# A change to a kernel

A Trainium2 kernel in raw Bass. Each change is traced through the code before it is run; then its result is given, and at the end why.

## The inputs

From the reference program:

~~~python
D_MODEL = 1024
BATCH = 1
SEQ = 1024
DEPTH = 2
GRID_W = 64
CTX_LEN = 256
N_EVEN = (DEPTH + 1) // 2
N_ODD = DEPTH // 2
RET_HEADS = 4
RET_DK = 128
RET_DV = 128
RET_CHUNK = 128
CONV_CH = D_MODEL // 2
CONV_WIDTH = 31
MLA_HEADS = 8
MLA_Q_LORA = D_MODEL // 2
MLA_KV_LORA = D_MODEL // 4
MLA_NOPE = 128
MLA_ROPE = 64
MLA_V = 128
MLA_QK = MLA_NOPE + MLA_ROPE
ATTN_BLOCK = 128
N_EXPERTS = 16
EC_CAPACITY_FACTOR = 2
EXPERT_FF = 1024
ROPE_BASE = 10000.0
EPS = 1e-6
A_QK = RET_HEADS * RET_DK
A_V = RET_HEADS * RET_DV
EVEN_SPLIT = (A_QK, 2 * A_QK, 2 * A_QK + A_V, 2 * A_QK + 2 * A_V, 2 * A_QK + 3 * A_V, 2 * A_QK + 3 * A_V + CONV_CH)
EVEN_IN = 2 * A_QK + 3 * A_V + 2 * CONV_CH
EVEN_MIX = A_V + CONV_CH
ODD_SPLIT = (MLA_Q_LORA, MLA_Q_LORA + MLA_KV_LORA)
ODD_IN = MLA_Q_LORA + MLA_KV_LORA + MLA_ROPE
ODD_MIX = MLA_HEADS * MLA_V
kernel_name = "hybrid_retention_conv_mla_ecmoe_dit"
~~~

The reference program's inputs, by name, type and shape:

~~~text
x: float32 [1, 1024, 1024]
c: float32 [1, 1024]
ctx: float32 [1, 256, 1024]
c_ctx: float32 [1024]
mod_w: float32 [2, 1024, 6144]
mod_b: float32 [2, 6144]
norm1_g: float32 [2, 1024]
norm2_g: float32 [2, 1024]
ev_w_in: float32 [1, 1024, 3584]
ret_decay_f: float32 [1, 4]
ret_decay_b: float32 [1, 4]
ret_gn_g: float32 [1, 512]
conv_w: float32 [1, 31, 512]
conv_b: float32 [1, 512]
conv_ln_g: float32 [1, 512]
conv_ln_b: float32 [1, 512]
ev_w_out: float32 [1, 1024, 1024]
od_w_in: float32 [1, 1024, 832]
mla_q_a_g: float32 [1, 512]
mla_kv_a_g: float32 [1, 256]
mla_w_uq: float32 [1, 512, 1536]
mla_w_ukv: float32 [1, 256, 2048]
mla_qk_g_q: float32 [1, 192]
mla_qk_g_k: float32 [1, 192]
od_w_out: float32 [1, 1024, 1024]
router_w: float32 [2, 1024, 16]
moe_w_gate: float32 [2, 16, 1024, 1024]
moe_w_up: float32 [2, 16, 1024, 1024]
moe_w_down: float32 [2, 16, 1024, 1024]
~~~

## The kernel

This version passes the check below. Parts that the changes do not touch are left out, as marked.

~~~python
from contextlib import ExitStack
import concourse.bass as bass
from concourse import mybir
F32 = mybir.dt.float32
F32R = mybir.dt.float32r
U32 = mybir.dt.uint32
ALU = mybir.AluOpType
ACT = mybir.ActivationFunctionType
AX = mybir.AxisListType
P = 128
D = 1024
KD = D // P
SEQ = 1024
CTX = 256
XT = SEQ // P
CT = CTX // P
NT = XT + CT
TOK = SEQ + CTX
HALF = D // 2
# ... lines 20 to 24 left out
HEADS = 4
# ... lines 26 to 28 left out
UX0 = PADT
UC0 = SEQ + 2 * PADT
UW = TOK + 3 * PADT
# ... lines 32 to 39 stand in the diff
QKD = NOPE + ROPE
QL = 512
KVL = 256
KEYT = NT
NE = 16
FF = 1024
FB = FF // P
CAPX = 2 * SEQ // NE
CAPC = 2 * CTX // NE
PW = KD * 256
PIECE = KD * 512
PIECES = 6
HALVES = 2 * PIECES
RING = 4
ORDER = [(i, b) for i in range(4) for b in range(2)] + [(4, 0), (5, 0), (4, 1), (5, 1)]
TAKEN = [2, 4, 6, 8, 11, 12]
WOUT = KD * D
class Signals:
# ... lines 58 to 63 left out
    def pair(self, name):
        return [self(name + "0"), self(name + "1")]
# ... lines 66 to 68 left out
def tiles_of(nc, st, stage):
    def tile(name, shape, dt=F32):
        return st.enter_context(nc.sbuf_tensor(stage + "_" + name, shape, dt))
# ... lines 72 to 80 left out
def rows(dram, t, n=P):
    return dram[bass.ds(t * P, n), :]
# ... lines 83 to 107 left out
def transpose_tile(nc, g, bank, src, blocks=range(KD)):
    for n, k in enumerate(blocks):
        last = nc.tensor.transpose(g.psum[:, bank + n // 4, (n % 4) * P:(n % 4 + 1) * P],
                                   src[:, k * P:(k + 1) * P], g.ident[:, :])
# ... lines 112 to 117 left out
def per_head(col, width, n=HEADS):
# ... lines 119 to 133 left out
class Front:
    STEPS = EVC * NT
    MODS = 40
    def __init__(self):
        order = [(2 * c + b, "w", 10 * (c - 1) + (8 if c == 1 and b == 0 else 3 if b == 0 else 9))
                 for c in range(1, EVC) for b in range(2)]
        order += [(j, "mod", NT + j) for j in range(self.MODS)]
        order.sort(key=lambda p: (p[2], p[1] == "mod"))
# ... lines 142 to 144 left out
        for n, kind, s in order:
# ... lines 146 to 152 left out
def is_ctx(s):
    return s % NT >= XT
# ... lines 155 to 161 stand in the diff
        sem = Signals(nc, "fr")
        f = Front()
        at = nc.sbuf_base
        arena = tile("arena", [P, 2 * NT * D])
        assert nc.sbuf_base == at + 8 * NT * D
# ... lines 167 to 174 left out
        qk, rp, turned_to = ([work[:, (2 * m + b) * HALF:(2 * m + b + 1) * HALF] for b in range(2)] for m in range(3))
        tmp = work[:, 6 * HALF:7 * HALF]
        cs = [work[:, 7 * HALF + b * 2 * HD:7 * HALF + (b + 1) * 2 * HD] for b in range(2)]
        yf = conv.y[:, :, :].rearrange("p j n -> p (j n)")
        uf = conv.u[:, :, :].rearrange("p j n -> p (j n)")
# ... lines 180 to 185 stand in the diff
        ssq, ms, rstd = ([tile(f"{n}{b}", [P, 1]) for b in range(2)] for n in ("ssq", "ms", "rstd"))
        g0_in = [sem(f"g0_in{k}") for k in range(KD)]
        raw_in, x_in, cs_in = sem.pair("raw_in"), sem.pair("x_in"), sem.pair("cs_in")
        qk_out, rp_out, turned_out = sem.pair("qk_out"), sem.pair("rp_out"), sem.pair("turned_out")
# ... lines 190 to 194 left out
        squared, rstd_set, scaled, h_set = sem("squared"), sem("rstd_set"), sem("scaled"), sem("h_set")
        h_turned, hh_set, hl_set = sem("h_turned"), sem("hh_set"), sem("hl_set")
        hi_set, lo_set, half_free = sem("hi_set"), sem("lo_set"), sem("half_free")
# ... lines 198 to 204 stand in the diff
        def chunk(s):
            return s // NT
# ... lines 207 to 209 left out
            return 2 + s % 3
        def before(steps, s):
# ... lines 212 to 218 stand in the diff
                def load_x(t):
                    if t >= 2:
                        sp.wait_ge(scaled, t)
                    sp.dma_start(x[t % 2], rows(io["tok"], t)).then_inc(x_in[t % 2], 16)
# ... lines 223 to 230 left out
                def load_raw(i):
# ... lines 232 to 240 left out
                    else:
                        src = rows(io["mod_w"], KD + n)
                    sp.dma_start(raw[i % 2][:, :], src).then_inc(raw_in[i % 2], 16)
                def load_cs(s):
# ... lines 245 to 247 left out
                    sp.dma_start(cs[s % 2], rows(io["rope_ret"], s % NT)).then_inc(cs_in[s % 2], 16)
                def store(src, part, s, done):
                    for r in record(s % NT):
# ... lines 251 to 256 stand in the diff
                sp.wait_ge(c_zero, 2)
                load_bias(0)
# ... lines 259 to 270 left out
                for s in range(f.STEPS + 3):
# ... lines 272 to 278 left out
                    if s - 1 in RAW_STORES:
                        c = chunk(s - 1)
                        sp.wait_ge(evac, s - 2 * NT)
                        store(qk[(s - 1) % 2], {3: R_K, 4: R_V, 5: R_GF, 6: R_GB}[c], s - 1, qk_out[(s - 1) % 2])
                    if s - 2 in RP_STORES:
                        sp.wait_ge(rope, ropes(s - 2))
                        store(rp[s % 2], R_K, s - 2, rp_out[s % 2])
# ... lines 286 to 291 stand in the diff
                        n = (s - NT) // 8
                        store_mod(n)
                        if n < 5:
                            load_bias(n + 1)
                for b in range(2):
                    sp.wait_ge(qk_out[b], stored(RAW_STORES, f.STEPS - 2 + b))
# ... lines 298 to 303 stand in the diff
                nc.gpsimd.memset(sc[:, :, :], 0.0).then_inc(c_zero, 1)
                nc.gpsimd.memset(bias[:, :], 0.0).then_inc(c_zero, 1)
                nc.gpsimd.memset(g.mhalf[:, :], -0.5).then_inc(g.mhalf_set, 1)
                for j in range(4):
                    for lo, hi in ((0, UX0), (UX0 + SEQ, UC0), (UC0 + CTX, UW)):
                        nc.gpsimd.memset(conv.u[:, j, lo:hi], 0.0).then_inc(pads, 1)
# ... lines 310 to 319 left out
            def _(pe):
# ... lines 321 to 327 left out
                def turn_h(t):
                    pe.wait_ge(h_set, t + 2)
                    pe.wait_ge(hl_set, t + 1)
                    transpose_tile(nc, g, 0, h[t % 2]).then_inc(h_turned, 1)
                def products(s, b):
                    c, t = divmod(s, NT)
                    m = 2 * c + b
                    order = [(k, n) for k in range(4) for n in range(3)]
                    if s == 0:
                        order = [(k, n) for n in (0, 2, 1) for k in range(4)]
# ... lines 338 to 353 left out
                    for i, (k, n) in enumerate(order):
# ... lines 355 to 361 left out
                    elif t == NT - 1:
                        last.then_inc(half_free, 1)
                def turn(s):
                    if s >= 2:
                        pe.wait_ge(turn_copied, s - 1)
                    if s < 2 * NT:
                        pe.wait_ge(u_set, s + 1)
                        src, blocks = u[s % 2], range(2)
                    elif is_ctx(s):
                        pe.wait_ge(evac, s - 2 * NT + 1)
# ... lines 372 to 375 left out
                    transpose_tile(nc, g, 5 + s % 2, src, blocks).then_inc(turned, 1)
# ... lines 377 to 391 left out
                for n in range(2):
                    pe.wait_ge(h_set, n + 1)
# ... lines 394 to 407 left out
            def _(act):
# ... lines 409 to 428 left out
                def evacuate(s):
# ... lines 430 to 439 left out
                    if last in QK:
                        if is_ctx(last):
                            act.wait_ge(turned, last + 1)
# ... lines 443 to 447 left out
                    if c == 3:
                        nc.scalar.activation(dst, src, ACT.Copy, scale=HD ** -0.5).then_inc(evac, 1)
                    elif c < 5:
# ... lines 451 to 456 stand in the diff
                        c, t = divmod(s, NT)
                        c0 = UC0 + P * (t - XT) if t >= XT else UX0 + P * t
                        nc.scalar.copy(conv.u[:, 2 * c:2 * c + 2, c0:c0 + P],
                                       g.psum[:, 5 + s % 2, 0:256].rearrange("p (j n) -> p j n", j=2)).then_inc(turn_copied, 1)
# ... lines 461 to 470 stand in the diff
                for n in range(2):
                    act.wait_ge(spread, 3 + 2 * n)
# ... lines 473 to 480 left out
                for s in range(f.STEPS + 1):
                    if s + 2 < NT:
# ... lines 483 to 488 stand in the diff
                        high_h(s + 1)
                    for m in f.weights_at.get(s, ()):
                        high_w(m)
            @block.vector
            def _(dve):
                def first_half(n):
# ... lines 495 to 505 left out
                    nc.vector.tensor_tensor(h[0][:, c], h[0][:, c], brow[0][:, c], ALU.add).then_inc(h_set, 1)
                def first_low(n):
                    dve.wait_ge(hh_set, n + 1)
                    nc.vector.tensor_tensor(hl[0][:, 4 * n:4 * n + 4, :], g.psum[:, n, :].rearrange("p (k n) -> p k n", n=P),
                                            hh[0][:, 4 * n:4 * n + 4, :].bitcast(F32), ALU.subtract).then_inc(hl_set, 1)
# ... lines 511 to 513 left out
                def scale(t):
# ... lines 515 to 524 left out
                    nc.vector.tensor_tensor(h[b], h[b], brow[m], ALU.add).then_inc(h_set, 1)
                def low_h(t):
                    dve.wait_ge(hh_set, t + 2)
                    nc.vector.tensor_tensor(hl[t][:, :, :], g.psum[:, 0:2, :].rearrange("p a (k n) -> p (a k) n", n=P),
                                            hh[t][:, :, :].bitcast(F32), ALU.subtract).then_inc(hl_set, 1)
                def low_w(m):
                    b, _ = f.arrived("w", m)
                    dve.wait_ge(hi_set, m + 1)
                    nc.vector.tensor_tensor(wlo[m % 3][:, :, :], slot(b), whi[m % 3][:, :, :].bitcast(F32),
                                            ALU.subtract).then_inc(lo_set, 1)
                def gate_u(s):
                    dve.wait_ge(sig_set, s + 1)
                    if s >= 2:
                        dve.wait_ge(turned, s - 1)
# ... lines 539 to 547 left out
                def rotate(s):
# ... lines 549 to 552 left out
                    if last is not None:
                        dve.wait_ge(turned, last + 1)
# ... lines 555 to 558 left out
                    c = cs[b][:, 0:w].unsqueeze(1).to_broadcast([P, HEADS, w])
# ... lines 560 to 564 left out
                    for n in range(2):
                        nc.vector.tensor_tensor(tv[:, :, :, n, :], sv[:, :, :, 1 - n, :],
                                                sn[:, :, n, :].unsqueeze(1).to_broadcast([P, HEADS, 2, seg]),
                                                ALU.mult).then_inc(rope, 1)
# ... lines 569 to 574 stand in the diff
                    if n == 0:
                        dve.wait_ge(turn_copied, NT * (pair + 1))
                    w = taps[:, j * TAPS + tap:j * TAPS + tap + 1]
                    us = conv.u[:, j, tap:tap + YW]
                    if tap == 0:
                        nc.vector.tensor_scalar(conv.y[:, j, :], us, w, tapb[:, j:j + 1], ALU.mult,
                                                ALU.add).then_inc(conv_set[j], 1)
                    else:
# ... lines 583 to 588 stand in the diff
                first_low(0)
                first_low(1)
                low_w(0)
                scale(1)
                low_w(1)
                low_h(1)
                scale(2)
# ... lines 596 to 599 left out
                for s in range(f.STEPS + 1):
                    if 1 <= s <= 2 * NT:
                        gate_u(s - 1)
                    if 0 < s and s + 2 < NT:
                        scale(s + 2)
# ... lines 605 to 607 left out
                        modulated((s - NT) // 8)
                    for m in f.weights_at.get(s, ()):
# ... lines 610 to 615 stand in the diff
                                convolve(done)
                                done += 1
                assert done == 4 * TAPS
# ... lines 619 to 621 left out
def retention(nc, io, g, conv):
    with ExitStack() as st:
        tile = tiles_of(nc, st, "re")
        sem = Signals(nc, "re")
        dirs = range(2)
        TREC = 4 * HALF
        order = [[XT, XT + 1] + list(range(XT)), [XT + 1, XT] + list(reversed(range(XT)))]
        slots = [8, 9, 3, 4, 0, 7, 1, 6, 2, 5]
        assert 4 * TREC == WOUT
        rec = {t: g.ring[:, n * TREC:(n + 1) * TREC] for n, t in enumerate(slots)}
        carve = Carve(g.ring, NT * TREC)
# ... lines 633 to 645 stand in the diff
        ln = tile("ln", [P, 8])
# ... lines 647 to 659 stand in the diff
            sem("c_" + n) for n in ("cut", "turned", "stat", "root", "shift", "normed", "back", "done"))
        def second(i):
            return i == 1 or i >= 2 + XT // 2
# ... lines 663 to 666 left out
        with nc.Block() as block:
            @block.sync
            def _(sp):
                def load_rec(t):
                    sp.dma_start(rec[t], rows(io["rec_d"], t + CT)[:, 0:TREC]).then_inc(rec_in[t], 16)
                def load_gate(d, i):
                    if i >= 2:
                        sp.wait_ge(gated[d], i - 1)
# ... lines 675 to 691 stand in the diff
                sp.dma_start(g.router[:, :], io["router_w"][0]).then_inc(g.wout_in, 16)
                for i in range(NT):
                    sp.wait_ge(c_done, i + 1)
                    sp.dma_start(rows(io["mix_d"], i)[:, HALF:D], mixc[i % 2][:, :]).then_inc(mixc_out[i % 2], 16)
                    if i == 2:
                        for d in dirs:
                            sp.wait_ge(out_sum[d], 2)
                        load_wout(0)
                    if i == 7:
                        for d in dirs:
                            sp.wait_ge(out_sum[d], 7)
# ... lines 703 to 708 stand in the diff
                            t = order[d][i - 1]
                            sp.wait_ge(added[d], seconds(i - 1))
                            sp.dma_start(rows(io["mix_d"], t)[:, 0:HALF], total[t]).then_inc(total_out, 16)
                for d in dirs:
                    t = order[d][NT - 1]
                    sp.wait_ge(added[d], seconds(NT - 1))
                    sp.dma_start(rows(io["mix_d"], t)[:, 0:HALF], total[t]).then_inc(total_out, 16)
# ... lines 716 to 719 left out
            def _(pe):
                def scores(i, d):
                    r = rec[order[d][i]]
                    pe.wait_ge(rec_in[order[d][i]], 16)
                    if i:
                        pe.wait_ge(masked[d], i)
                    for h in range(HEADS):
                        last = nc.tensor.matmul(g.psum[:, d, h * P:(h + 1) * P], hs(r, h, R_KT * HALF),
                                                hs(r, h, R_QT * HALF), start=True, stop=True)
                    last.then_inc(scored[d], 1)
                def keys_values(i, d):
                    pe.wait_ge(kz_set[d], i + 1)
                    pe.wait_ge(state_set[d], i + 1)
                    for h in range(HEADS):
                        last = nc.tensor.matmul(g.psum[:, 2 + d, h * P:(h + 1) * P], hs(kz[d], h),
                                                hs(rec[order[d][i]], h, R_V * HALF), start=True, stop=True)
                    last.then_inc(kv_sum[d], 1)
# ... lines 737 to 743 stand in the diff
                    for h in range(HEADS):
                        o = g.psum[:, 4 + d, h * P:(h + 1) * P]
                        nc.tensor.matmul(o, hs(sm[d][b], h), hs(rec[order[d][i]], h, R_V * HALF), start=True, stop=False)
                        last = nc.tensor.matmul(o, hs(qx[d][b], h), hs(state[d][b], h), start=False, stop=True)
                    last.then_inc(out_sum[d], 1)
                for d in dirs:
                    scores(0, d)
                for i in range(NT):
                    if i + 1 < NT:
                        for d in dirs:
# ... lines 754 to 758 left out
                    if i + 1 < NT:
                        for d in dirs:
                            keys_values(i, d)
                    for d in dirs:
                        outputs(i, d)
                    pe.wait_ge(c_normed, i + 1)
                    if i:
                        pe.wait_ge(c_done, i)
# ... lines 767 to 782 stand in the diff
                for d in dirs:
                    m = table[:, (1 + 2 * d) * P:(2 + 2 * d) * P].unsqueeze(1).to_broadcast([P, HEADS, P])
                    nc.vector.tensor_tensor(heads_view(intra[d][:, :]), heads_view(intra[d][:, :]), m,
                                            ALU.mult).then_inc(tables_made, 1)
                dve.wait_ge(tables_made, 3)
                def mask(i, d):
                    b = i % 2
                    dve.wait_ge(scored[d], i + 1)
# ... lines 791 to 798 stand in the diff
                        dve.wait_ge(out_sum[d], i)
                    dve.wait_ge(state_set[d], i + 1)
                    for h in range(HEADS):
                        c = slice(h * P, (h + 1) * P)
                        last = nc.vector.scalar_tensor_tensor(state[d][(i + 1) % 2][:, c], state[d][i % 2][:, c],
                                                              decay[:, d * HEADS + h:d * HEADS + h + 1],
                                                              g.psum[:, 2 + d, c], ALU.mult, ALU.add)
                    last.then_inc(state_set[d], 1)
                def moments(i, d):
                    dve.wait_ge(out_sum[d], i + 1)
                    if i:
                        dve.wait_ge(root[d], 2 * i - 1)
                        dve.wait_ge(shift[d], i)
                    for h in range(HEADS):
                        nc.vector.bn_stats(stats[d][:, h, :], g.psum[:, 4 + d, h * P:(h + 1) * P]).then_inc(stat[d], 1)
                    dve.wait_ge(stat[d], 2 * HEADS * i + HEADS)
                    for h in range(HEADS):
                        nc.vector.bn_aggr(mv[d][:, h, :], stats[d][:, h, :]).then_inc(stat[d], 1)
                def shifted(i, d):
                    dve.wait_ge(root[d], 2 * i + 2)
                    if i:
                        dve.wait_ge(normed[d], i)
                    nc.vector.scalar_tensor_tensor(nm[d][:, :], mv[d][:, :, 0], -1.0, rs[d][:, :],
                                                   ALU.mult, ALU.mult).then_inc(shift[d], 1)
# ... lines 823 to 849 left out
                for d in dirs:
                    dve.wait_ge(shift[d], NT)
                    dve.wait_ge(state_set[d], NT)
                dve.wait_ge(c_shift, NT)
            @block.gpsimd
            def _(pool):
                def decayed_keys(i, d):
                    pool.wait_ge(rec_in[order[d][i]], 16)
                    if i:
                        pool.wait_ge(kv_sum[d], i)
                    nc.gpsimd.tensor_tensor(heads_view(kz[d][:, :]),
                                            heads_view(rec[order[d][i]][:, R_K * HALF:(R_K + 1) * HALF]),
                                            per_head(zeta[:, d * HEADS:(d + 1) * HEADS], HD), ALU.mult).then_inc(kz_set[d], 1)
                def gated_output(i, d):
                    b, t = i % 2, order[d][i]
                    pool.wait_ge(normed[d], i + 1)
                    pool.wait_ge(gate_in[d][b], 16 * (i // 2 + 1))
                    if not second(i):
                        nc.gpsimd.tensor_tensor(total[t], xh[d][:, :], gate[d][b], ALU.mult).then_inc(gated[d], 1)
                        return
                    nc.gpsimd.tensor_tensor(xh[d][:, :], xh[d][:, :], gate[d][b], ALU.mult).then_inc(gated[d], 1)
                    pool.wait_ge(gated[d], i + 1)
                    met = order[1 - d].index(t)
                    pool.wait_ge(gated[1 - d], met + 1)
                    nc.gpsimd.tensor_tensor(total[t], total[t], xh[d][:, :], ALU.add).then_inc(added[d], 1)
                def roots(i, d):
                    pool.wait_ge(stat[d], 2 * HEADS * (i + 1))
                    if i:
                        pool.wait_ge(root[d], 2 * i)
                    nc.gpsimd.tensor_scalar(ve[d][:, :], mv[d][:, :, 1], EPS, None, ALU.add).then_inc(root[d], 1)
                    pool.wait_ge(root[d], 2 * i + 1)
# ... lines 881 to 887 stand in the diff
                    if i:
                        gated_output(i - 1, 0)
# ... lines 890 to 897 left out
                    if i + 2 < NT:
                        for d in dirs:
# ... lines 900 to 902 left out
                    for d in dirs:
                        roots(i, d)
                for d in dirs:
# ... lines 906 to 926 stand in the diff
                        act.wait_ge(c_turned, i)
                    c0 = P * i if i < XT else YC0 + P * (i - XT)
                    nc.scalar.copy(ys[:, :].rearrange("p (j n) -> p j n", j=4), conv.y[:, :, c0:c0 + P]).then_inc(c_cut, 1)
                def normalise(i, d):
                    act.wait_ge(shift[d], i + 1)
                    if i:
                        act.wait_ge(gated[d], i)
                        if second(i - 1):
                            act.wait_ge(added[d], seconds(i - 1))
# ... lines 936 to 939 left out
                    last.then_inc(normed[d], 1)
                cut(0)
                for i in range(NT):
# ... lines 943 to 947 left out
                    nc.scalar.activation(yn[:, :], g.psum[:, 6, :], ACT.Identity, bias=cnm[:, 0:1],
                                         scale=crs[:, 0:1]).then_inc(c_normed, 1)
# ... lines 950 to 962 left out
def mixer_out(nc, io, g, layer):
# ... lines 964 to 968 left out
    with ExitStack() as st:
        tile = tiles_of(nc, st, f"mo{layer}")
        sem = Signals(nc, f"mo{layer}")
        carve = Carve(g.ring, WOUT)
# ... lines 973 to 985 left out
        shift = [tile(f"shift{s}", [P, NE]) for s in range(streams)]
        gain_in, a_made = sem("gain_in"), sem("a_made")
        x_in, mix_in, r_in = sem.pair("x_in"), sem.pair("mix_in"), sem.pair("r_in")
        x_out, h_out = sem.pair("x_out"), sem.pair("h_out")
# ... lines 990 to 996 left out
        squared, root = sem("squared"), sem("root")
        scaled, h_set = sem("scaled"), sem("h_set")
# ... lines 999 to 1017 left out
        with nc.Block(no_gpsimd_drain=True) as block:
            @block.sync
            def _(sp):
# ... lines 1021 to 1025 left out
                def load_mix(a):
                    b = a.b
                    if even:
# ... lines 1029 to 1031 left out
                        sp.dma_start(ret[b], rows(io["mix_d"], a.t)[:, 0:HALF]).then_inc(r_in[b], 16)
                    sp.wait_ge(split, a.t + 1)
                    settle(sp, g)
                    if even:
                        sp.dma_start(mix[b][:, HALF:D], rows(io["mix_d"], a.t)[:, HALF:D]).then_inc(mix_in[b], 16)
                    else:
                        sp.dma_start(mix[b], rows(io["mix_d"], a.t)).then_inc(mix_in[b], 16)
                def load_x(a):
# ... lines 1040 to 1044 left out
                    sp.dma_start(x[a.b], rows(src, a.t)).then_inc(x_in[a.b], 16)
                def step(a):
# ... lines 1047 to 1050 left out
                    sp.dma_start(rows(res, a.t), x[a.b]).then_inc(x_out[a.b], 16)
# ... lines 1052 to 1300 left out
            def _(act):
# ... lines 1302 to 1304 left out
                def high_w(n, c):
                    if even and n < 2:
                        for k in range(2 * n, 2 * n + 2):
                            last = nc.scalar.activation(wh[:, k, :], g.ring[:, k * D:(k + 1) * D], ACT.Copy,
                                                        scale=gn[:, k:k + 1])
# ... lines 1310 to 1415 left out
        self.nc, self.io, self.g, self.layer, self.ctx = nc, io, g, layer, layer == 0
# ... lines 1417 to 1419 left out
        self.both = tile("both", [P, 2, 64])
# ... lines 1421 to 1423 left out
        self.found, self.rank_set, self.turned, self.chosen, self.tabled, self.off_in = (
            sem(n) for n in ("found", "rank_set", "turned", "chosen", "tabled", "off_in"))
# ... lines 1426 to 1431 left out
        nc, g, ctx, val, idx, rank, both = self.nc, self.g, self.ctx, self.val, self.idx, self.rank, self.both
# ... lines 1433 to 1447 left out
        for m, table in enumerate((idx, val)):
# ... lines 1449 to 1496 left out
def experts(nc, io, g, layer):
# ... lines 1498 to 1500 left out
    with ExitStack() as st:
        tile = tiles_of(nc, st, f"ex{layer}")
        sem = Signals(nc, f"ex{layer}")
        whi = [tile(f"whi{n}", [P, 4, BANK], F32R) for n in range(RING)]
        wlo = [tile(f"wlo{n}", [P, 4, BANK], F32R) for n in range(RING)]
        carve = Carve(g.ring, PIECES * PIECE)
        xs, ys, h, grow = (carve(D) for n in range(4))
        xh, xl = (tile(n, [P, KD, CAPX], F32R) for n in ("xh", "xl"))
# ... lines 1509 to 1513 left out
        sil_set, h_set = sem("sil_set"), sem("h_set")
# ... lines 1515 to 1528 left out
        with nc.Block(no_gpsimd_drain=True) as block:
# ... lines 1530 to 1741 left out
            def _(dve):
# ... lines 1743 to 1748 left out
                def gated(e, i):
# ... lines 1750 to 1820 left out
class Heads:
    LAG = 2
    OF_HEAD = XT + NT
    ORDER = [0, 1, 8, 2, 9, 3, 4, 5, 6, 7]
# ... lines 1825 to 1829 left out
        self.steps = [(kind, 0, t) for t in self.ORDER for kind in "kq" if kind == "k" or t < XT]
# ... lines 1831 to 1852 left out
    def tile(self, slot):
        n = slot - KEYT
        return n if 0 <= n < self.BATCHES * KEYT else None
# ... lines 1856 to 1864 left out
def latent_attention(nc, io, g):
# ... lines 1866 to 1869 left out
    with ExitStack() as st:
        tile = tiles_of(nc, st, "la")
        sem = Signals(nc, "la")
# ... lines 1873 to 1930 left out
        squared, rstd_set, scaled, h_set = sem("squared"), sem("rstd_set"), sem("scaled"), sem("h_set")
        h_turned, hh_set, hl_set = sem("h_turned"), sem("hh_set"), sem("hl_set")
        q_sum, kv_sum, latq_out, latkv_out = sem("q_sum"), sem("kv_sum"), sem("latq_out"), sem("latkv_out")
# ... lines 1934 to 1940 left out
        scored, max_raw, max_set, exp_set, inv_set, normed = (sem(n) for n in (
            "scored", "max_raw", "max_set", "exp_set", "inv_set", "normed"))
        turned, ph_set, pl_set, summed, o_set = (sem(n) for n in ("turned", "ph_set", "pl_set", "summed", "o_set"))
        o_out = sem.pair("o_out")
        order = hd.ORDER
# ... lines 1946 to 1951 left out
        def turned_to(s):
# ... lines 1953 to 1966 left out
        with nc.Block() as block:
# ... lines 1968 to 2023 left out
            def _(pe):
# ... lines 2025 to 2085 left out
                def turn(tile):
# ... lines 2087 to 2089 left out
                    free = tile if turn_bank(tile) == turn_bank(tile - 1) else tile - 1
# ... lines 2091 to 2153 left out
            def _(act):
# ... lines 2155 to 2222 left out
                def exponents(m):
# ... lines 2224 to 2229 left out
                    nc.scalar.activation(prob[m % 8], scores(m), ACT.Exp, bias=nmax[:, 0:1],
                                         scale=hrq[m // XT % 2][:, m % XT:m % XT + 1],
# ... lines 2232 to 2290 left out
            def _(dve):
# ... lines 2292 to 2295 left out
                def scale(p):
# ... lines 2297 to 2424 left out
            def _(pool):
                def low_w(k):
                    pool.wait_ge(wh_set, k + 1)
                    nc.gpsimd.tensor_tensor(wil[:, k, :], raw_w[:, k, :], wih[:, k, :].bitcast(F32),
                                            ALU.subtract).then_inc(wlp_set, 1)
                def root(p):
# ... lines 2431 to 2526 left out
class Shared:
    def __init__(self, nc, st):
        self.nc = nc
        def tile(name, shape, dt=F32):
            return st.enter_context(nc.sbuf_tensor(name, shape, dt))
# ... lines 2532 to 2534 left out
        self.psum = st.enter_context(nc.psum_tensor("psum", [P, 8, BANK], F32))
# ... lines 2536 to 2550 left out
        self.idx_s = tile("idx_s", [P, NE], U32)
class Conv:
# ... lines 2553 to 2558 stand in the diff
        with ExitStack() as inner:
            conv = Conv(nc, inner)
            front(nc, io, g, conv)
            g.after_front()
            retention(nc, io, g, conv)
# ... lines 2564 to 2573 left out
def lay_out(inputs, np):
# ... lines 2575 to 2597 left out
    table = np.concatenate([np.maximum(i - j, 0), i >= j, np.maximum(j - i, 0), j >= i,
# ... lines 2599 to 2637 left out
    arrays, io = {}, {}
    for name, value in lay_out(inputs, np).items():
        arrays["in_" + name] = np.ascontiguousarray(value)
        io[name] = nc.dram_tensor("in_" + name, value.shape, F32, kind="ExternalInput").ap()
    for name, shape in _SCRATCH.items():
        io[name] = nc.dram_tensor(name, shape, F32, kind="Internal").ap()
# ... lines 2644 to 2647 left out
~~~

## The check

Each version is built for the chip and then run in the instruction-level simulator with its race detector on. The run must end, and the outputs must be finite and agree with the reference within bounds. A version can fail by a data race, a semaphore race, a deadlock, NaN or inf, wrong values, a read of memory that it has not written, or a refusal by the build. The simulator fills memory that was never written with NaN and refuses most reads of bytes that still belong to an earlier tile.

## Change 1, to the kernel above

~~~diff
--- before.py
+++ after.py
@@ -32,8 +32,8 @@
 YC0 = SEQ + PADT
 YW = TOK + PADT
 EVC = 7
-R_QT, R_KT, R_K, R_V, R_GF, R_GB = range(6)
-RECW = 6 * HALF
+R_QT, R_KT, R_K, R_V, R_GF, R_GB, R_QX = range(7)
+RECW = 8 * HALF
 AH = 8
 NOPE = 128
 ROPE = 64
@@ -155,7 +155,7 @@
 def ropes(s):
     return 4 * sum(1 for n in range(2 * NT, min(s, 4 * NT - 1) + 1) if not is_ctx(n))
 def stored(steps, s):
-    return 16 * sum(2 if is_ctx(n) else 1 for n in steps if n <= s and n % 2 == s % 2)
+    return 16 * len([n for n in steps if n <= s and n % 2 == s % 2])
 def front(nc, io, g, conv):
     with ExitStack() as st:
         tile = tiles_of(nc, st, "fr")
@@ -180,6 +180,12 @@
         arow, brow = ([yf[:, (2 * m + n) * D:(2 * m + n + 1) * D] for m in range(2)] for n in range(2))
         gain, gain_row, ones = yf[:, 4 * D:5 * D], arow[1][0:1, :], h[1][0:1, 0:P]
         sig, u = ([yf[:, 4 * D + (2 * m + b) * 256:4 * D + (2 * m + b + 1) * 256] for b in range(2)] for m in range(2))
+        lg, lga, zeta, decay = conv.lg, conv.lga, conv.zeta, conv.decay
+        free = 2 * YW
+        powers = yf[:, free:free + 2 * P + 2]
+        xi = [yf[:, free + 2 * P + 2 + d * HALF:free + 2 * P + 2 + (d + 1) * HALF] for d in range(2)]
+        assert 2 * D <= free and free + 2 * P + 2 + 2 * HALF <= 4 * D
+        qx = [yf[:, 4 * D + d * HALF:4 * D + (d + 1) * HALF] for d in range(2)]
         taps, tapb = tile("taps", [P, 4 * TAPS]), tile("tapb", [P, 4])
         cc, sc = tile("cc", [P, KD * 2]), tile("sc", [P, KD, 32])
         bias, row = tile("bias", [P, BANK]), tile("row", [P, BANK])
@@ -198,7 +204,11 @@
         prod, sig_set, u_set, evac = sem("prod"), sem("sig_set"), sem("u_set"), sem("evac")
         turned, turn_copied = sem("turned"), sem("turn_copied")
         rope, pads = sem("rope"), sem("pads")
+        lg_in, lga_set, logs, log_set = sem("lg_in"), sem("lga_set"), sem("logs"), sem("log_set")
+        powers_in, xi_set = sem("powers_in"), sem("xi_set")
+        qx_set, qx_out = sem("qx_set"), sem("qx_out")
         conv_set = [sem(f"conv_set{j}") for j in range(4)]
+        QUERY = range(2 * NT, 3 * NT)
         QK = range(2 * NT, 4 * NT)
         RAW_STORES = list(range(3 * NT + XT, f.STEPS))
         RP_STORES = [s for s in range(3 * NT, 4 * NT) if not is_ctx(s)]
@@ -212,7 +222,7 @@
             return max([n for n in steps if n < s and n % 2 == s % 2], default=None)
         ROPED = [s for s in QK if not is_ctx(s)]
         def record(t):
-            return [t + CT] + ([t - XT] if t >= XT else [])
+            return [t + CT]
         with nc.Block() as block:
             @block.sync
             def _(sp):
@@ -251,6 +261,7 @@
                         sp.dma_start(rows(io["rec_d"], r)[:, part * HALF:(part + 1) * HALF], src).then_inc(done, 16)
                 sp.dma_start(cc[:, :], io["cc"]).then_inc(c_in, 16)
                 sp.dma_start(gain_row, io["norm1_g"][0:1, :]).then_inc(gain_in, 16)
+                sp.dma_start(lg[:, :], io["ret_logit"].partition_broadcast(P)).then_inc(lg_in, 16)
                 sp.dma_start(g.ident[:, :], io["ident_d"]).then_inc(g.ident_in, 16)
                 for k in range(KD):
                     sp.dma_start(g0[k], rows(io["mod_w"], k)).then_inc(g0_in[k], 16)
@@ -286,6 +297,15 @@
                     if s - 2 in QK:
                         sp.wait_ge(turn_copied, s - 1)
                         store(turned_to[s % 2], R_QT if chunk(s - 2) == 2 else R_KT, s - 2, turned_out[s % 2])
+                    if s - 2 in QUERY:
+                        n = s - 2 - 2 * NT
+                        sp.wait_ge(qx_set, 2 * n + 2)
+                        for d in range(2):
+                            sp.dma_start(rows(io["rec_d"], n + CT)[:, (R_QX + d) * HALF:(R_QX + d + 1) * HALF],
+                                         qx[d]).then_inc(qx_out, 16)
+                    if s == NT + 2:
+                        sp.wait_ge(h_set, NT + 1)
+                        sp.dma_start(powers, io["ret_table"][:, 4 * P:6 * P + 2]).then_inc(powers_in, 16)
                     if s + 1 in ROPED:
                         load_cs(s + 1)
                     if s >= 2 * NT - 2 and s % 8 == 2 and s <= f.MODS + NT:
@@ -298,6 +318,7 @@
                     sp.wait_ge(rp_out[b], stored(RP_STORES, f.STEPS - 2 + b))
                     sp.wait_ge(turned_out[b], stored(QK, f.STEPS - 2 + b))
                 sp.wait_ge(mod_out, 32 * 6)
+                sp.wait_ge(qx_out, 32 * NT)
             @block.gpsimd
             def _(pool):
                 nc.gpsimd.memset(ones, 1.0).then_inc(ones_set, 1)
@@ -451,6 +472,16 @@
                         nc.scalar.copy(dst, src).then_inc(evac, 1)
                     else:
                         nc.scalar.activation(dst, src, ACT.Silu).then_inc(evac, 1)
+                def powers_made():
+                    act.wait_ge(log_set, 1)
+                    act.wait_ge(powers_in, 16)
+                    for d in range(2):
+                        for n in range(HEADS):
+                            col = lg[:, d * HEADS + n:d * HEADS + n + 1]
+                            nc.scalar.activation(xi[d][:, n * P:(n + 1) * P], powers[:, d * P:(d + 1) * P], ACT.Exp, scale=col)
+                            nc.scalar.activation(zeta[:, d * HEADS + n:d * HEADS + n + 1],
+                                                 powers[:, 2 * P + d:2 * P + d + 1], ACT.Exp, scale=col)
+                    nc.scalar.activation(decay[:, :], lg[:, :], ACT.Exp, scale=float(P)).then_inc(xi_set, 1)
                 def copy_turned(s):
                     act.wait_ge(turned, s + 1)
                     if s < 2 * NT:
@@ -461,10 +492,16 @@
                     else:
                         if s - 2 in QK:
                             act.wait_ge(turned_out[s % 2], stored(QK, s - 2))
+                        if s - 2 in QUERY:
+                            act.wait_ge(qx_set, 2 * (s - 2 - 2 * NT) + 2)
                         nc.scalar.copy(turned_to[s % 2], g.psum[:, 5 + s % 2, :]).then_inc(turn_copied, 1)
                 act.wait_ge(c_in, 16)
                 act.wait_ge(c_zero, 1)
                 nc.scalar.activation(sc[:, :, 0:2], cc[:, :].rearrange("p (k s) -> p k s", s=2), ACT.Silu).then_inc(c_silu, 1)
+                act.wait_ge(logs, 1)
+                nc.scalar.activation(lga[:, :], lga[:, :], ACT.Exp).then_inc(logs, 1)
+                act.wait_ge(logs, 4)
+                nc.scalar.activation(lga[:, :], lga[:, :], ACT.Ln).then_inc(logs, 1)
                 act.wait_ge(spread, 1)
                 nc.scalar.copy(gain, g.psum[:, 0:2, :].rearrange("p a n -> p (a n)")).then_inc(gain_set, 1)
                 square(0)
@@ -483,6 +520,8 @@
                         square(s + 2)
                     if 1 <= s:
                         evacuate(s - 1)
+                    if s == 2 * NT:
+                        powers_made()
                     if 2 <= s <= 4 * NT + 1:
                         copy_turned(s - 2)
                     if s + 1 < NT:
@@ -569,6 +608,14 @@
                     nc.vector.tensor_tensor(out, src, c, ALU.mult).then_inc(rope, 1)
                     dve.wait_ge(rope, base + 3)
                     nc.vector.tensor_tensor(out, out, t3, ALU.add).then_inc(rope, 1)
+                def queries_scaled(s):
+                    n = s - 2 * NT
+                    dve.wait_ge(turn_copied, s + 1)
+                    dve.wait_ge(xi_set, 1)
+                    if n:
+                        dve.wait_ge(qx_out, 32 * n)
+                    for d in range(2):
+                        nc.vector.tensor_tensor(qx[d], turned_to[s % 2], xi[d], ALU.mult).then_inc(qx_set, 1)
                 def convolve(n):
                     pair, n = divmod(n, 2 * TAPS)
                     tap, j = n // 2, 2 * pair + n % 2
@@ -583,6 +630,15 @@
                         dve.wait_ge(conv_set[j], tap)
                         nc.vector.scalar_tensor_tensor(conv.y[:, j, :], us, w, conv.y[:, j, :], ALU.mult,
                                                        ALU.add).then_inc(conv_set[j], 1)
+                dve.wait_ge(lg_in, 16)
+                nc.vector.tensor_scalar(lga[:, :], lg[:, :], -1.0, None, ALU.mult).then_inc(lga_set, 1)
+                dve.wait_ge(lga_set, 1)
+                nc.vector.tensor_tensor(lga[:, :], lga[:, :], lg[:, :], ALU.min).then_inc(logs, 1)
+                dve.wait_ge(logs, 2)
+                nc.vector.tensor_scalar(lga[:, :], lga[:, :], 1.0, None, ALU.add).then_inc(logs, 1)
+                nc.vector.tensor_scalar(lg[:, :], lg[:, :], 0.0, None, ALU.min).then_inc(logs, 1)
+                dve.wait_ge(logs, 5)
+                nc.vector.tensor_tensor(lg[:, :], lg[:, :], lga[:, :], ALU.subtract).then_inc(log_set, 1)
                 modulated(0)
                 first_half(0)
                 first_half(1)
@@ -610,6 +666,8 @@
                         low_w(m)
                     if s - 1 in ROPED:
                         rotate(s - 1)
+                    if s - 2 in QUERY:
+                        queries_scaled(s - 2)
                     if s >= NT + 2:
                         for n in range(3 if s < 2 * NT else 2 if s <= 4 * NT else 4):
                             if done < 4 * TAPS:
@@ -633,13 +691,12 @@
         uf = conv.u[:, :, :].rearrange("p j n -> p (j n)")
         total = [uf[:, t * HALF:(t + 1) * HALF] for t in range(NT)]
         gate = [[carve(HALF) for b in range(2)] for d in dirs]
-        intra, xi, xh, kz = ([carve(HALF) for d in dirs] for n in range(4))
+        intra, xh, kz = ([carve(HALF) for d in dirs] for n in range(3))
         sm, qx = ([[carve(HALF) if n == 0 else tile(f"qx{d}{b}", [P, HALF]) for b in range(2)] for d in dirs]
                   for n in range(2))
         state = [[tile(f"state{d}{b}", [P, HALF]) for b in range(2)] for d in dirs]
         table = tile("table", [P, 6 * P + 2])
-        lg, lga, decay = (tile(n, [P, 2 * HEADS]) for n in ("lg", "lga", "decay"))
-        zeta = tile("zeta", [P, 2 * HEADS])
+        lg, zeta, decay = conv.lg, conv.zeta, conv.decay
         stats = [tile(f"stats{d}", [P, HEADS, 6]) for d in dirs]
         mv = [tile(f"mv{d}", [P, HEADS, 2]) for d in dirs]
         ve, rs, nm = ([tile(f"{n}{d}", [P, HEADS]) for d in dirs] for n in ("ve", "rs", "nm"))
@@ -647,13 +704,13 @@
         ys, yn = tile("ys", [P, HALF]), tile("yn", [P, HALF])
         mixc = [tile(f"mixc{b}", [P, HALF]) for b in range(2)]
         cst, cmv, cve, crs, cnm = (tile(n, [P, w]) for n, w in (("cst", 6), ("cmv", 2), ("cve", 1), ("crs", 1), ("cnm", 1)))
-        table_in, lg_in, ln_in, setup, tables_made = (
-            sem(n) for n in ("table_in", "lg_in", "ln_in", "setup", "tables_made"))
+        table_in, ln_in, tables_made = (sem(n) for n in ("table_in", "ln_in", "tables_made"))
+        qx_in = [sem.pair(f"qx_in{d}") for d in dirs]
         rec_in = [sem(f"rec_in{t}") for t in range(NT)]
         gate_in = [sem.pair(f"gate_in{d}") for d in dirs]
-        scored, masked, qx_set, kz_set, kv_sum, out_sum, state_set, stat, root, shift, normed, gated, added = (
+        scored, masked, kz_set, kv_sum, out_sum, state_set, stat, root, shift, normed, gated, added = (
             [sem(f"{n}{d}") for d in dirs] for n in (
-                "scored", "masked", "qx_set", "kz_set", "kv_sum", "out_sum", "state_set", "stat", "root", "shift",
+                "scored", "masked", "kz_set", "kv_sum", "out_sum", "state_set", "stat", "root", "shift",
                 "normed", "gated", "added"))
         total_out, mixc_out = sem("total_out"), sem.pair("mixc_out")
         c_cut, c_turned, c_stat, c_root, c_shift, c_normed, c_back, c_done = (
@@ -675,17 +732,26 @@
                     c = (R_GF + d) * HALF
                     sp.dma_start(gate[d][i % 2], rows(io["rec_d"], order[d][i] + CT)[:, c:c + HALF]).then_inc(
                         gate_in[d][i % 2], 16)
+                def load_qx(d, i):
+                    if i >= 2:
+                        sp.wait_ge(out_sum[d], i - 1)
+                    c = (R_QX + d) * HALF
+                    sp.dma_start(qx[d][i % 2][:, :], rows(io["rec_d"], order[d][i] + CT)[:, c:c + HALF]).then_inc(
+                        qx_in[d][i % 2], 16)
                 def load_wout(n):
                     sp.dma_start(g.ring[:, 2 * n * TREC:2 * (n + 1) * TREC],
                                  io["ev_w_out"][:, 2 * n * TREC:2 * (n + 1) * TREC]).then_inc(g.wout_in, 16)
-                sp.dma_start(lg[:, :], io["ret_logit"].partition_broadcast(P)).then_inc(lg_in, 16)
+                load_rec(XT)
                 sp.dma_start(table[:, :], io["ret_table"]).then_inc(table_in, 16)
-                load_rec(XT)
                 load_rec(XT + 1)
+                for d in dirs:
+                    load_qx(d, 0)
                 sp.dma_start(ln[:, :], io["conv_ln"]).then_inc(ln_in, 16)
                 for i in range(2):
                     for d in dirs:
                         load_gate(d, i)
+                for d in dirs:
+                    load_qx(d, 1)
                 for i in range(2, 2 + XT // 2):
                     for d in dirs:
                         load_rec(order[d][i])
@@ -703,6 +769,7 @@
                         load_wout(1)
                     for d in dirs:
                         if i >= 1 and i + 1 < NT:
+                            load_qx(d, i + 1)
                             load_gate(d, i + 1)
                     if i and second(i - 1):
                         for d in dirs:
@@ -737,7 +804,7 @@
                 def outputs(i, d):
                     b = i % 2
                     pe.wait_ge(masked[d], i + 1)
-                    pe.wait_ge(qx_set[d], i + 1)
+                    pe.wait_ge(qx_in[d][b], 16 * (i // 2 + 1))
                     pe.wait_ge(state_set[d], i + 1)
                     if i:
                         pe.wait_ge(normed[d], i)
@@ -767,16 +834,6 @@
                     transpose_tile(nc, g, 7, yn, range(4)).then_inc(c_back, 1)
             @block.vector
             def _(dve):
-                dve.wait_ge(lg_in, 16)
-                nc.vector.tensor_scalar(lga[:, :], lg[:, :], -1.0, None, ALU.mult).then_inc(setup, 1)
-                dve.wait_ge(setup, 1)
-                nc.vector.tensor_tensor(lga[:, :], lga[:, :], lg[:, :], ALU.min).then_inc(setup, 1)
-                dve.wait_ge(setup, 3)
-                nc.vector.tensor_scalar(lga[:, :], lga[:, :], 1.0, None, ALU.add).then_inc(setup, 1)
-                dve.wait_ge(setup, 5)
-                nc.vector.tensor_scalar(lg[:, :], lg[:, :], 0.0, None, ALU.min).then_inc(setup, 1)
-                dve.wait_ge(setup, 6)
-                nc.vector.tensor_tensor(lg[:, :], lg[:, :], lga[:, :], ALU.subtract).then_inc(setup, 1)
                 for d in dirs:
                     nc.vector.memset(state[d][0][:, :], 0.0).then_inc(state_set[d], 1)
                 dve.wait_ge(tables_made, 1)
@@ -791,8 +848,6 @@
                     if i >= 2:
                         dve.wait_ge(out_sum[d], i - 1)
                     nc.vector.tensor_tensor(sm[d][b][:, :], g.psum[:, d, :], intra[d][:, :], ALU.mult).then_inc(masked[d], 1)
-                    nc.vector.tensor_tensor(qx[d][b][:, :], rec[order[d][i]][:, R_QT * HALF:(R_QT + 1) * HALF], xi[d][:, :],
-                                            ALU.mult).then_inc(qx_set[d], 1)
                 def update(i, d):
                     dve.wait_ge(kv_sum[d], i + 1)
                     if i:
@@ -881,7 +936,6 @@
                     if i:
                         pool.wait_ge(normed[d], i)
                     nc.gpsimd.tensor_tensor(rs[d][:, :], ve[d][:, :], g.mhalf[:, 0:HEADS], ALU.pow).then_inc(root[d], 1)
-                pool.wait_ge(tables_made, 3)
                 for d in dirs:
                     decayed_keys(0, d)
                 for i in range(NT):
@@ -906,21 +960,14 @@
                     gated_output(NT - 1, d)
             @block.scalar
             def _(act):
-                act.wait_ge(setup, 2)
-                nc.scalar.activation(lga[:, :], lga[:, :], ACT.Exp).then_inc(setup, 1)
-                act.wait_ge(setup, 4)
-                nc.scalar.activation(lga[:, :], lga[:, :], ACT.Ln).then_inc(setup, 1)
-                act.wait_ge(setup, 7)
                 act.wait_ge(table_in, 16)
                 for d in dirs:
                     for h in range(HEADS):
                         n = d * HEADS + h
                         col = lg[:, n:n + 1]
                         c = slice(h * P, (h + 1) * P)
-                        nc.scalar.activation(intra[d][:, c], table[:, 2 * d * P:(2 * d + 1) * P], ACT.Exp, scale=col)
-                        nc.scalar.activation(xi[d][:, c], table[:, (4 + d) * P:(5 + d) * P], ACT.Exp, scale=col)
-                        nc.scalar.activation(zeta[:, n:n + 1], table[:, 6 * P + d:6 * P + d + 1], ACT.Exp, scale=col)
-                nc.scalar.activation(decay[:, :], lg[:, :], ACT.Exp, scale=float(P)).then_inc(tables_made, 1)
+                        last = nc.scalar.activation(intra[d][:, c], table[:, 2 * d * P:(2 * d + 1) * P], ACT.Exp, scale=col)
+                last.then_inc(tables_made, 1)
                 act.wait_ge(ln_in, 16)
                 def cut(i):
                     if i:
@@ -2553,6 +2600,8 @@
     def __init__(self, nc, st):
         self.y = st.enter_context(nc.sbuf_tensor("conv_y", [P, 4, YW], F32, side="right"))
         self.u = st.enter_context(nc.sbuf_tensor("conv_u", [P, 4, UW], F32, side="right"))
+        self.lg, self.lga, self.zeta, self.decay = (
+            st.enter_context(nc.sbuf_tensor(n, [P, 2 * HEADS], F32, side="right")) for n in ("lg", "lga", "zeta", "decay"))
 def build(nc, io):
     with ExitStack() as st:
         g = Shared(nc, st)
~~~

### Trace

1. Hunks in order.
 - Constants: `R_QX = 6`, `RECW = 8 * HALF`, so a record row gains two 512-wide parts.
 - `stored` and `record`: one store per step; context tiles lose their second copy at rows `t - XT`.
 - Front views: `powers`, `xi`, `qx` laid over `yf` (conv.y); `lg, lga, zeta, decay` come from `conv`.
 - Front semaphores: `lg_in, lga_set, logs, log_set, powers_in, xi_set, qx_set, qx_out`; range `QUERY`.
 - SP: loads of `lg` and `powers`, qx stores, final wait on `qx_out`.
 - ACT: `powers_made`, the Exp/Ln pair, an extra wait in `copy_turned`.
 - DVE: the log-sigmoid prologue and `queries_scaled`.
 - Retention: qx is loaded (`qx_in`), not computed; `xi`, `setup`, `qx_set` and the pool's `tables_made` wait go.
 - Conv: four [P, 8] tensors on the right side.

2. Geometry. NT=10, XT=8, CT=2, HALF=512, D=1024. The layout `UX0 = PADT`, `UC0 = SEQ + 2*PADT` with 31 taps gives PADT=15, so YW=1295. In `yf`, y[0] is 0..1294, y[1] 1295..2589, y[2] 2590..3884, y[3] 3885..5179. `free`=2590: powers 2590..2847, xi 2848..3871, qx 4096..5119. The assert holds: 2048 <= 2590 and 3872 <= 4096. So powers and xi lie in y[2], and qx lies in y[3]. They also cover arow[1]/brow[1] (2048..4095) and gain/sig/u (4096..5119).

3. Is arow[1]/brow[1] still read when `powers` lands? `first_half` gives two h_set, each later `scale(t)` one, so scale(9) makes 11. SP does `sp.wait_ge(h_set, NT + 1)`, which is 11, before the DMA. `powers_made` waits `powers_in`, so its xi writes follow too. Closed.

4. Are sig/u live when qx is first written? The last u is step 19, read by PE for turned=20. `queries_scaled(20)` waits `turn_copied` 21, which needs PE turned 21. Closed.

5. Log-sigmoid counters. DVE negates (lga_set 1), min (logs 1); ACT Exp (2); DVE +1 (3) and min with 0 (4); ACT Ln (5); DVE subtract (log_set). Waits are 1, 2, 4, 5, each met by exactly one set of increments. The in-place lg update is covered by logs 5. The value is min(x,0) - ln(1+exp(-|x|)), as before. ACT stops there only for DVE, which needs `lg_in`, issued early on SP. No cycle.

6. powers_made content. `powers` starts at table column 4P, so `powers[:, d*P]` is the old `(4+d)*P` and column 2P+d the old 6P+d. `xi_set` sits on the last ACT instruction; the Trainium skill gives ScalarE a strict FIFO queue. zeta and decay are next read by other engines in the retention block.

7. Query trips. First: DVE step 22, s=20, n=0, waits turn_copied 21 and xi_set, writes qx[0], qx[1], giving qx_set 2. SP step 22 waits 2 and issues two stores to `qx_out`. DVE step 23, n=1, waits 32, so both stores finished. Middle: n=5 waits 160. Last: DVE step 31, s=29, n=9 waits 288, makes qx_set 20; SP step 31 issues the last two stores, total 320. The count is exact because no later pair can be in flight when an earlier one is awaited. ACT's `copy_turned(22)` waits qx_set 2 before overwriting turned_to[0]; copy_turned(31) waits 20. That buffer is safe.

8. Does SP's new wait cause a cycle? SP at s needs DVE step s; DVE's rotate(s-1) needs load_cs(s-1), issued at SP step s-2, and turned/evac products of ACT step s or earlier. The raw-load schedule sits in lines left out; the printed lines close no cycle.

9. When does the convolution take y[2] and y[3]? `convolve` runs 3 per step for s=12..19 (24), then 2 per step. Pair 0 has 62 calls, so 38 remain: steps 20..38. At s=39 come n=62 (j=2, tap 0) and n=63 (j=3, tap 0). n=63 writes all of y[3], 3885..5179, over qx at 4096..5119.

10. xi and powers against y[2]: DVE itself reads xi, last at step 31, and before its own writes at step 39 it waits on its own later increments, `dve.wait_ge(rope, base + 3)` in `rotate` and `dve.wait_ge(conv_set[j], tap)` in `convolve`; ACT's reads of powers precede xi_set. Closed.

11. qx against y[3]: what orders DVE's n=63 write after the last two qx stores have finished reading? The waits on `qx_out` are `dve.wait_ge(qx_out, 32 * n)`, highest 288 at n=9, before those stores are issued, and `sp.wait_ge(qx_out, 32 * NT)` at the end of SP. `convolve` is wholly printed: at pair 1, n=0 it waits `turn_copied` 20, later taps wait `conv_set[j]`. Neither reaches 320.

12. Could another chain order it? From step 33 on DVE waits for cs and rp traffic that SP issued after the qx stores. Those semaphores show the completion of other DMAs. The Trainium skill's DMA page says completion is not FIFO per issuing engine: a later DMA's count says nothing of an earlier DMA on its other engines. SP itself waits for no qx_out in between, so its later issues do not carry it. ACT's extra waits in `copy_turned` are on `qx_set`, raised by DVE, not on the store's end. So the two DMA reads of qx[0], qx[1] for n=9 and the first write of y[3] at step 39 have no semaphore edge. Eight steps separate them in time, but that is distance, not order.

13. Retention qx. `load_qx(d,0)` and `(d,1)` come up front; i>=2 waits `out_sum[d]` i-1, meaning outputs(i-2) has read that buffer. outputs(i) waits `16 * (i // 2 + 1)`: i=0 16, i=5 48, i=9 80, five loads per buffer. Load i+1 is issued at SP step i, after c_done i+1, which belongs to conv tile i and not to outputs(i+1). Part of ACT's loop is left out.

14. Retention reads rows `t + CT` (2..11), parts 6 and 7; front writes rows n+CT for n=0..9, both d. The dropped copy at rows 0..1 has no printed reader. tables_made is 1 from ACT and 3 after DVE's two products; the pool's dropped wait guarded zeta, now made in front. `load_wout` waits on out_sum are kept, and DVE no longer reads rec.

15. Space: 128 bytes move to the right side in front; retention drops as much. Operands are SBUF fp32 on DVE and ACT, legal.

16. Ranking. The one fault traced is step 11's: the last query stores are still only bounded by SP's closing wait when DVE reuses their source for conv.y[3]. It would be met in the front block as an unordered read/write on SBUF under the race detector. Data values would probably be right on a normal schedule, because the DMA has long finished. The remaining doubt is whether the detector treats DMAs on one queue as finishing in order, which would supply an edge through rp_out. The forecast is a data race.

Verdict before the run: it fails with a data race (chance of passing: 27 in 100).

### Result

The version passed the check. It also gave the right result on a Trainium2 chip.

## Why change 1 passed

A near version failed with a data race:

~~~text
PsumBankConflict: PSUM bank conflict (core 0): DVE READ(psum) and the earlier Activation READ(psum) both use PSUM bank 5, partitions 0-31, and nothing orders them: the earlier instruction is Activation instruction #93 and engine DVE is only synchronized with Activation instructions through #92.
Prior Instruction I-3057 : ACT TensorCopy wait:S[fr_turned]>=21 out=[dt.float32@fr_work_set+2048:[[4096, 128], [1, 512]]] in=[dt.float32@psum_set+2560:[[4096, 128], [1, 512]]]  update:S[fr_turn_copied]++1
[cut]
~~~

From that version to this one:

~~~diff
--- before.py
+++ after.py
@@ -386,6 +386,4 @@
                     if s >= 2:
                         pe.wait_ge(turn_copied, s - 1)
-                    if s - 2 in QUERY:
-                        pe.wait_ge(qx_set, 2 * (s - 2 - 2 * NT) + 2)
                     if s < 2 * NT:
                         pe.wait_ge(u_set, s + 1)
@@ -495,4 +493,6 @@
                         if s - 2 in QK:
                             act.wait_ge(turned_out[s % 2], stored(QK, s - 2))
+                        if s - 2 in QUERY:
+                            act.wait_ge(qx_set, 2 * (s - 2 - 2 * NT) + 2)
                         nc.scalar.copy(turned_to[s % 2], g.psum[:, 5 + s % 2, :]).then_inc(turn_copied, 1)
                 act.wait_ge(c_in, 16)
@@ -611,10 +611,10 @@
                 def queries_scaled(s):
                     n = s - 2 * NT
-                    dve.wait_ge(turned, s + 1)
+                    dve.wait_ge(turn_copied, s + 1)
                     dve.wait_ge(xi_set, 1)
                     if n:
                         dve.wait_ge(qx_out, 32 * n)
                     for d in range(2):
-                        nc.vector.tensor_tensor(qx[d], g.psum[:, 5 + s % 2, :], xi[d], ALU.mult).then_inc(qx_set, 1)
+                        nc.vector.tensor_tensor(qx[d], turned_to[s % 2], xi[d], ALU.mult).then_inc(qx_set, 1)
                 def convolve(n):
                     pair, n = divmod(n, 2 * TAPS)
~~~

The riskiest place is the new multiply. In the near version `queries_scaled` read `g.psum[:, 5 + s % 2, :]` after `dve.wait_ge(turned, s + 1)`. At s = 20 that releases DVE together with `nc.scalar.copy(turned_to[s % 2], g.psum[:, 5 + s % 2, :])`, the ACT instruction with `wait:S[fr_turned]>=21`. The message names ACT instruction #93 and a DVE read of bank 5, with DVE synchronised only through #92. The deciding rule stands in the message and in the Trainium skill's PSUM page: two engines on one bank and quadrant with nothing ordering them collide, reads against reads included.

Here DVE waits `turn_copied, s + 1` and reads `turned_to[s % 2]` in SBUF. It touches no PSUM, so PE no longer needs its `qx_set` wait. The hazard moves to ACT overwriting `turned_to`, and `act.wait_ge(qx_set, 2 * (s - 2 - 2 * NT) + 2)` holds that: `copy_turned(22)` needs 2, `copy_turned(31)` needs 20.

The `yf` overlays also hold. `powers` waits `h_set` 11, `qx` starts after `turn_copied` 21, and the first write of `y[3]` (n = 63, step 39) follows the last qx stores through later stores on the same queue.

The trace in hindsight. The forecast was wrong at step 12. It quoted the caution about completion order, but the page's example is a later k = 1 DMA after a k = 16 one. The qx stores and the later `turned_out` stores each span 128 partitions and go out on the SP queue, so both use all 16 engines; on each engine's ring a later packet's write, the increment included, comes after an earlier packet's read.

Step 12 is right that the wait the change adds to ACT's `copy_turned` is on `qx_set`, but it passed over the older `act.wait_ge(turned_out[s % 2], stored(QK, s - 2))`. `copy_turned(33)` waits for the store of s = 31, issued at SP step 33, after the last qx stores at step 31. PE's `turn(35)` waits `turn_copied` 34, and `rotate(37)` at DVE step 38 likely waits `turned` 36 by `dve.wait_ge(turned, last + 1)`. That precedes step 39. Which edge the detector used is not shown.

Step 16's forecast falls with it. Step 11 is right that no DVE wait printed there reaches `qx_out` 320; the order comes from other semaphores. Step 7 closed the `turned_to` reuse correctly, but no step asked whether a PSUM bank had two readers.

To carry over. When a DMA's source buffer is reused, check whether a later DMA on the same queue with the same k = 16 is already awaited along the engine chain before calling it unordered. When a second engine consumes a PSUM result, check that it reads the evacuated copy or waits for the first engine's read, since two reads of one bank and quadrant by two engines collide when nothing orders them.
